# A change to a kernel

A Trainium2 kernel in raw Bass. Each change is traced through the code before it is run; then its result is given, and at the end why.

## The inputs

From the reference program:

~~~python
D_MODEL = 1024
BATCH = 1
SEQ = 512
DEPTH = 1
GRID_W = 64
N_Q_HEADS = 16
N_KV_HEADS = 4
HEAD_DIM = 64
ROPE_THETA = 10000.0
Q_BLOCK = 128
SSD_EXPAND = 2
D_INNER = SSD_EXPAND * D_MODEL
SSD_HEAD_DIM = 64
N_SSD_HEADS = D_INNER // SSD_HEAD_DIM
N_SSD_GROUPS = 4
D_STATE = 128
D_CONV = 5
CHUNK = 128
D_FF = 4 * D_MODEL
EPS = 1e-6
ATTN_Q_DIM = N_Q_HEADS * HEAD_DIM
ATTN_KV_DIM = N_KV_HEADS * HEAD_DIM
CONV_DIM = D_INNER + 2 * N_SSD_GROUPS * D_STATE
D_IN_PROJ = ATTN_Q_DIM + 2 * ATTN_KV_DIM + CONV_DIM + D_INNER + 2 * N_SSD_HEADS + 2 * D_MODEL
DEPTH_2 = 2
N_A = max(1, DEPTH_2 // 2)
N_B = DEPTH_2 - N_A
D_RNN = 1280
RNN_BLOCKS = 10
RNN_BW = D_RNN // RNN_BLOCKS
CONV_WIDTH = 4
LRU_C = 8.0
N_HEADS = 8
QK_NOPE = 128
QK_ROPE = 64
V_DIM = 128
KV_RANK = 256
Q_RANK = 384
ATTN_SCALE = (QK_NOPE + QK_ROPE) ** -0.5
_drawn_inputs = setup_inputs
def setup_inputs(seed=0):
    out = dict(first_inputs(seed))
    for name, value in second_inputs(seed + 1).items():
        if name != "x":
            out[name + "_2"] = value
    return out
def setup_inputs(seed=0):
    import zlib
    import numpy as np
    out = dict(_drawn_inputs(seed))
    spreads = {}
    factors = {'norm1_w': 8.0,
     'norm2_w': 5.822,
     'q_norm_w': 8.0,
     'k_norm_w': 8.0,
     'conv_b': 8.0,
     'ssd_D': 8.0,
     'ssd_norm_w': 8.0,
     'norm_a_2': 4.027,
     'b_rg_2': 8.0,
     'b_ig_2': 8.0,
     'norm_kv_2': 8.0,
     'kv_norm_2': 8.0,
     'norm_b_2': 8.0,
     'q_norm_2': 8.0,
     'final_norm_2': 2.839}
    for name, (base, spread) in spreads.items():
        noise = np.random.default_rng([zlib.crc32(name.encode()), seed]).standard_normal(out[name].shape)
        drawn = base * np.exp(spread * noise) if base else spread * noise
        out[name] = __import__('jax').numpy.asarray(drawn.astype(out[name].dtype))
    for name, factor in factors.items():
        out[name] = (out[name] * factor).astype(out[name].dtype)
    return out
~~~

## The kernel

This version passes the check below. Parts that the changes do not touch are left out, as marked.

~~~python
from contextlib import ExitStack
import concourse.bass as bass
from concourse import mybir
F32 = mybir.dt.float32
F32R = mybir.dt.float32r
BF16 = mybir.dt.bfloat16
ALU = mybir.AluOpType
ACT = mybir.ActivationFunctionType
AX = mybir.AxisListType.X
P = 128
D_MODEL, SEQ = 1024, 512
N_Q, N_KV, HD = 16, 4, 64
# ... lines 13 to 21 left out
NCH = SEQ // P
# ... lines 23 to 196 left out
        elif _k < POOLED.get(_name, 0):
            _p += _k > 0
            SQ_USED.append(("pool", max(_p, POOL_AT[_name] + 1)))
        else:
            _s += 1
            SQ_USED.append(("pe", _s))
    SUM_AT[_name] = _s
ADA_W = 2 * D_MODEL
ADA_G = 3
HALF_W = ADA_W // 2
ROW_GROUPS = 4
SUM_GROUPS = 4
ROW_W = HALF_W // ROW_GROUPS
PART_W = HALF_W // 4
PART_KT = PART_W // P
N_PARTS = 4
SWAP = [i ^ 16 for i in range(32)]
def slab_of(name):
    return TILES[name][1] // BPS
LAST_IN_BANK0 = [n for n in TILES if BANK_OF[n][0] == 0 and n in QK_AT or n == ("ga", N_EARLY - 2) and BANK_OF[n][0] == 0][-1]
LAST_TILE = {}
for _name in TILES:
    _, _at, _b = TILES[_name]
    for _s in range(_at // BPS, (_at + _b - 1) // BPS + 1):
        LAST_TILE[_s] = TILES[_name][0]
class Steps:
    def __init__(self, eng, sem):
        self.eng, self.sem, self.n = eng, sem, 0
    def __call__(self, ins):
        ins.then_inc(self.sem, 1)
        self.n += 1
    def settle(self, behind=0):
        self.eng.wait_ge(self.sem, self.n - behind)
def build(nc, d):
    with ExitStack() as ctx:
        stack = [ctx]
        def sb(name, shape, dt=F32):
            return stack[-1].enter_context(nc.sbuf_tensor(name, shape, dt))
        def sem(name):
            return ctx.enter_context(nc.semaphore(name))
        class Arena:
            def __enter__(self):
                stack.append(ExitStack())
# ... lines 240 to 245 stand in the diff
        xF = sb("x_stream", [P, KT, SEQ])
# ... lines 247 to 262 stand in the diff
            return prm[:, a:a + n]
        modc, gain1, gain2 = small[:, 0:48], small[:, 48:56], small[:, 56:64]
        csl, cth, eps = small[:, 64:72], small[:, 72:80], small[:, 80:81]
# ... lines 266 to 272 stand in the diff
            with Arena():
                piece = [sb(f"ada_piece{b}", [P, 2, HALF_W]) for b in range(KT)]
            with Arena():
                csB = sb("cs_rows", [P, 4, SEQ])
                Ex = sb("C_decayed", [P, 4, SEQ])
                Dm = sb("M", [P, 4, SEQ])
                XS = [sb(n, [P, NCH, P]) for n in ("X_state_f", "X_state_b", "X_tok")]
                BF = [sb(f"B_feat{b}", [P, SEQ]) for b in range(2)]
                CF = [sb(f"C_feat{b}", [P, SEQ]) for b in range(2)]
                BT = sb("B_tok", [P, NCH, P])
                prev = sb("states", [P, 2, 3, P])
                xsF = [sb(f"x_feat{b}", [P, SEQ]) for b in range(2)]
                R2 = 2 * N_SSD
                dtT, csT, aT, wS, decB, dtw = (sb(n, [P, NCH, R2]) for n in ("dt", "cs", "a", "dt_decay", "chunk_decay",
                                                                              "dt_work"))
                dtx = sb("dt_work2", [P, NCH, R2])
                lnT, lnCs = dtx, sb("log_dt_minus_cs", [P, NCH, R2])
                dtF = Dm[:, 1, :]
                csF = Dm[0:R2, 0, :]
            with Arena():
                rope1 = sb("rope1_table", [P, 2, SEQ])
                kHL = [sb(f"k_hi_over_lo{g}", [P, SEQ], F32R) for g in range(N_KV)]
                kH = [sb(f"k_hi{g}", [HD + 1, SEQ], F32R) for g in range(N_KV)]
                qHH = [sb(f"q_hi_twice{b}", [P, SEQ], F32R) for b in range(Q_RING)]
                qL = [sb(f"q_lo{b}", [HD + 1, SEQ], F32R) for b in range(Q_RING)]
                vv = sb("v_and_ones", [P, NCH, N_KV, HD + 1])
                PT = sb("probs", [P, NCH, SEQ])
                inv_den = [sb(f"inverse_sum{b}", [P, NCH]) for b in range(2)]
                qF = sb("q_full", [P, QT, SEQ])
                std_last = sq_sum
            with Arena():
                cH, cL = sb("c_hi", [P, KT, SEQ], F32R), sb("c_lo", [P, KT, SEQ], F32R)
                piece2 = [sb(f"ada2_piece{b}", [P, ADA_W]) for b in range(2)]
                acc2 = [sb(f"ada2_acc{b}", [P, ADA_W]) for b in range(2)]
        with Arena():
            xacc = [sb(f"xb_conv{b}", [P, SEQ]) for b in range(XB)]
            xH = [sb(f"xb_hi{b}", [P, SEQ], F32R) for b in range(XB)]
            xL = [sb(f"xb_lo{b}", [P, SEQ], F32R) for b in range(XB)]
            t2 = sb("tanh_half_log_a", [P, RT, SEQ])
            xbi = sb("gated_x", [P, RT, SEQ])
            yH = [sb(f"y_hi{b}", [P, SEQ], F32R) for b in range(RT - KT)]
            yL = [sb(f"y_lo{b}", [P, SEQ], F32R) for b in range(RT - KT)]
            root_v = [sb(f"root{b}", [P, SEQ]) for b in range(2)]
            sil = [sb(f"gate_silu{b}", [P, SEQ]) for b in range(2)]
            yF = sb("y_full", [P, SEQ])
        with Arena():
# ... lines 319 to 332 left out
        bank = [ctx.enter_context(nc.psum_tensor(f"bank{i}", [P, SEQ], F32)) for i in range(8)]
        PST = CB = bank[2]
        XT, STF, STB, YP = bank[3:7]
        M, S, OP, DEN = bank[3:5], bank[5:7], bank[7], bank[4]
# ... lines 337 to 343 left out
        ROW, OQ, OT = bank[0], (bank[7], bank[1]), bank[2]
# ... lines 345 to 363 left out
        hiA, hiB, hiC, hiY, hiK, hiX = (sem(f"hi_{n}") for n in "ABCYKX")
        rdyA, rdyB, rdyC, rdyY, rdyK, rdyX = (sem(f"ready_{n}") for n in "ABCYKX")
        dt_turned = sem("dt_turned")
        sp_x, sp_e = sem("softplus_arg"), sem("softplus_exp")
        a_ready, cs_done, cs_ev, tot_e, cs_sb, cs_dram = (sem(n) for n in ("dt_a", "cs_psum", "cs_tok", "decay_arg",
                                                                           "cs_rows_sb", "cs_rows_dram"))
        wdec, decb = sem("decay_state"), sem("decay_chunk")
        dt_floor, ln_ready, lncs_ready, raw_exp, exp_masked, x_kept = (sem(n) for n in (
            "dt_floor", "log_dt", "log_dt_minus_cs", "exponents", "exponents_masked", "x_by_token"))
        csb_in, e_ready, ed_ready = sem("cs_in"), sem("C_decay"), sem("M_exp")
        conv_th, conv_done, z_th = sem("conv_tanh"), sem("conv_done"), sem("z_tanh")
        xt_done, xs_sc, bt_done, bt_ev, cb_done = (sem(n) for n in ("x_turned", "x_scaled", "B_turned", "B_tok",
                                                                           "CB_psum"))
        m_ready, ce_ready, st_done, rec_done = sem("M_ready"), sem("CE_ready"), sem("states_psum"), sem("states_run")
        y_done, yz_ready = sem("y_psum"), sem("y_gated")
        k_ready, q_ready, fills = sem("k_ready"), sem("q_ready"), sem("fills")
        swapped, rot_step, rope_done = sem("halves_swapped"), sem("rotation_product"), sem("roped")
        turned = sem("pair_turned")
        qk_done, exp_done, pv_done, o_ev = sem("scores"), sem("probs"), sem("pv"), sem("attn_out")
        mx_done, mx_red, rows_done, row_ready = sem("max_scores"), sem("max_taken"), sem("max_row"), sem("max_row_in_q")
        mrg = sem("merged")
        lam_e, lam_l = sem("lam_exp"), sem("lam_ln")
        c20, rg_th, ig_th, t2_done, xbi_done, s_done, xbs_done = (sem(n) for n in (
            "conv2_first", "rg_tanh", "ig_tanh", "tanh_half", "gated_x", "sqrt_done", "gated_x_scaled"))
        xb_scaled, gt_scaled = sem("xb_scaled"), sem("gt_scaled")
        p_ready, a_exp, am1_done, a_full = (sem(n) for n in ("decay_variance", "decay", "decay_minus_one", "decay_full"))
        g_th = sem("gate_tanh")
        ck_x = sem("c_normed")
        kr_ready, kn_hi, qr_ready, qn_hi, gh_th = (sem(n) for n in (
            "krope", "kn_hi", "qrope", "qn_hi", "gate2_tanh"))
        qk2, exp2, pv2, o2, mxd2, mxr2, rows2, row2, yb = (sem(n) for n in (
            "scores2", "probs2", "pv2", "attn2_out", "max2_scores", "max2_taken", "max2_row", "max2_row_in_q", "attn2_gated"))
        fin_ready = sem("final_ready")
        lat_scaled, gh_scaled = sem("latent_scaled"), sem("gate2_scaled")
        den_added, den_done = sem("probs_added"), sem("denominator")
        rope2_in = sem("rope2_in")
        def wait_tile(eng, name):
            eng.wait_ge(gemm_done, TILES[name][0] + 1)
        def wait_evac(eng, name):
            b, used = BANK_OF[name]
            eng.wait_ge(evac[b], used + 1)
        def gb(name):
            return bank[BANK_OF[name][0]]
        def inc_evac(ins, name):
# ... lines 408 to 415 stand in the diff
            return by_token("fin")[:, half * NCH // 2:(half + 1) * NCH // 2]
        block = ctx.enter_context(nc.Block())
        @block.sync
        def _(sp):
            for n, dst in (("prm", prm), ("cst", cst), ("cstb", cstb)):
                sp.dma_start(dst[:, :], d[n]).then_inc(s_in, 16)
            for half in range(2):
                k = slice(half * KT // 2, (half + 1) * KT // 2)
                sp.dma_start(xF[:, k, :], d["x"][:, k, :]).then_inc(s_x[half], 16)
            for p in range(KT):
                sp.dma_start(piece[p][:, :, :], d["ada"][p].rearrange("p (k n) -> p k n", k=2)).then_inc(ada_in[p], 16)
                if p == KT // 2:
                    sp.dma_start(raw[0][:, :], d["ws"][0]).then_inc(w_in[0], 16)
            for s in range(1, RAW_RING):
                sp.dma_start(raw[s][:, :], d["ws"][s]).then_inc(w_in[s], 16)
            sp.dma_start(tbc[:, :], d["tb"].partition_broadcast(P)).then_inc(s_rates, 16)
            whole = (N_SLABS - RAW_RING + 1) // RAW_RING * RAW_RING
            with sp.Fori(RAW_RING, whole, RAW_RING) as s0:
                for b in range(RAW_RING):
                    sp.wait_ge(lo_done, s0 + (b - RAW_RING + 1))
                    sp.dma_start(raw[b][:, :], d["ws"][bass.ds(s0 + b, 1)].rearrange("o p n -> (o p) n"))\
                        .then_inc(w_in[b], 16)
            for s in range(whole, N_SLABS):
                sp.wait_ge(lo_done, s - RAW_RING + 1)
                sp.dma_start(raw[s % RAW_RING][:, :], d["ws"][s]).then_inc(w_in[s % RAW_RING], 16)
            out = d["out"].rearrange("k p n -> p k n")
            for half, step in ((0, 2), (1, 1)):
                w = token_half(half)
                for m in range(0, KT, step):
                    sp.wait_ge(fin_ready, half * KT + m + step)
                    sp.dma_start(out[:, m:m + step, w], xF[:, m:m + step, w]).then_inc(s_out, 16)
            sp.wait_ge(s_out, 16 * (KT + KT // 2))
        @block.gpsimd
        def _(pool):
            def fill_attention():
                parts = [(vv[:, :, :, HD:HD + 1], 1.0)]
                parts += [(r32(kH[g][HD:HD + 1, :]), 1.0) for g in range(N_KV)]
                for n, (part, value) in enumerate(parts):
                    nc.gpsimd.memset(part, value).then_inc(fills, 1)
                    pool.wait_ge(fills, n + 1)
            def add_square(norm, k):
                n, step = STAT_AT[norm][0] + k, POOL_AT[norm] + k - 1
                pool.wait_ge(sq_ready, n + 1)
# ... lines 459 to 508 left out
            def fold_low(n):
# ... lines 510 to 512 left out
                nc.gpsimd.tensor_tensor(halves[1][:, :, 1, :], halves[0][:, :, 1, :], r32(halves[1][:, :, 0, :]), ALU.subtract)\
                    .then_inc(lo_done, 1)
            def low(n, done):
                b = n % RING
                pool.wait_ge(hi_done, done)
                nc.gpsimd.tensor_tensor(wlo[b][:, :], raw[n % RAW_RING][:, :], r32(whi[b][:, :]), ALU.subtract)\
# ... lines 519 to 549 left out
        def _(act):
# ... lines 551 to 727 left out
            def max_row(h):
                act.wait_ge(rows_done, h + 1)
                A(qL[h % Q_RING][HD:HD + 1, :], ROW[0:1, :], ACT.Copy, scale=-1.0).then_inc(row_ready, 1)
# ... lines 731 to 804 left out
            for m in range(KT):
                hi_upto(slab_of(("wo", m)) + AHEAD)
                if m == KT - 1:
                    A(small[:, 81:82], eps, ACT.Sqrt)
# ... lines 809 to 863 left out
            def roots(first, count):
# ... lines 865 to 873 left out
                for n in range(first, first + count):
                    A(t2[:, n, :], t2[:, n, :], ACT.Identity, bias=ones[:, 0:1]).then_inc(a_full, 1)
# ... lines 876 to 959 left out
            def max_row2(h):
                act.wait_ge(rows2, h + 1)
                A(qrL[h % 2][QK_ROPE:QK_ROPE + 1, :], M[0][0:1, :], ACT.Copy, scale=-1.0).then_inc(row2, 1)
# ... lines 963 to 1000 left out
            A(small[:, 81:82], eps, ACT.Sqrt)
# ... lines 1002 to 1019 left out
        def _(pe):
# ... lines 1021 to 1086 left out
            def sum_squares(src, first, last):
                for c in range(NCH):
                    ins = mm(PST[:, c:c + 1], src[:, c * P:(c + 1) * P], ones[:, 0:1], start=(first and c == 0),
# ... lines 1090 to 1101 left out
            def qk_stat(name):
# ... lines 1103 to 1108 left out
                mm(PST[:, :], blk64, sq[n % 2][:, :], start=True, stop=True).then_inc(stat_mm, 1)
            def rows(norm):
                pe.wait_ge(rstd_ready, ROOT_AT[norm] + 1)
                r = by_token(norm)
                for c in range(NCH):
                    ins = nc.tensor.transpose(PST[:, c * P:(c + 1) * P], r[:, c:c + 1].broadcast_to([P, P]), ident)
# ... lines 1115 to 1118 left out
            def mod_sums(src, j):
# ... lines 1120 to 1122 left out
                for g in range(SUM_GROUPS):
                    r = slice(g * P // SUM_GROUPS, (g + 1) * P // SUM_GROUPS)
                    ins = mm(ADA[r, :], ones[:, r], src[:, g * SEQ:(g + 1) * SEQ], start=True, stop=True)
                ins.then_inc(mod_sum, 1)
            def turn_sums(j):
                pe.wait_ge(mod_kept, 1 + N_PARTS + j)
                for b in range(NCH):
                    ins = nc.tensor.transpose(ADA[:, b * P:(b + 1) * P], sums_row[:, b * P:(b + 1) * P], ident)
                ins.then_inc(ada_red, 1)
            def scale_piece(p):
                pe.wait_ge(ada_in[p], 16)
                for kk in range(2):
                    k = 2 * p + kk
                    for j in range(ROW_GROUPS):
                        r = slice(j * P // ROW_GROUPS, (j + 1) * P // ROW_GROUPS)
                        ins = mm(SCALE_ROWS[r, 0:ROW_W], csl[:, k:k + 1].broadcast_to([P, P // ROW_GROUPS]),
# ... lines 1139 to 1141 left out
            def shift_part(q):
# ... lines 1143 to 1147 left out
                for k in range(KT):
                    for j in range(PART_KT):
                        r = slice(j * P // PART_KT, (j + 1) * P // PART_KT)
                        ins = mm(SHIFT_ROWS[q % 2][r, 0:P], csl[:, k:k + 1].broadcast_to([P, P // PART_KT]),
                                 part[:, k, j * P:(j + 1) * P], start=(k == 0), stop=(k == KT - 1))
                ins.then_inc(mod_sum, 1)
            def turn_scale():
                pe.wait_ge(mod_kept, 1)
                for b in range(ROW_W // P):
                    ins = nc.tensor.transpose(SCALE_TURNED[:, b * P:(b + 1) * P], scale_rows[:, b * P:(b + 1) * P], ident)
                ins.then_inc(mod_turned, 1)
            def turn_shift(q):
# ... lines 1160 to 1162 left out
                nc.tensor.transpose(shift_turned[q], shift_rows[q], ident).then_inc(mod_turned, 1)
# ... lines 1164 to 1211 left out
            for dd, tri in ((0, trif), (1, trib)):
                r = slice(dd * N_SSD, (dd + 1) * N_SSD)
                mm(by_chunk[:, :, r], tri, aT[:, :, r], start=True, stop=True)
            for c in range(NCH):
                for dd, tri in ((0, trif), (1, trib)):
                    r = slice(dd * N_SSD, (dd + 1) * N_SSD)
                    mm(YP[r, c * P:(c + 1) * P], aT[:, c, r], tri, start=True, stop=True)
            ins = mm(STF[:, 0:NCH * R2], ones, aT[:, :, :].rearrange("p c r -> p (c r)"), start=True, stop=True)
# ... lines 1220 to 1230 left out
            for i in range(PAIRS):
# ... lines 1232 to 1236 left out
                for c in range(NCH):
                    ins = nc.tensor.transpose(XT[:, c * P:(c + 1) * P], xsF[i % 2][:, c * P:(c + 1) * P], ident)
                ins.then_inc(xt_done, 1)
                if pg == 0:
# ... lines 1241 to 1244 left out
                    for c in range(NCH):
                        ins = nc.tensor.transpose(STB[:, c * P:(c + 1) * P], BF[g % 2][:, c * P:(c + 1) * P], ident)
# ... lines 1247 to 1266 left out
                pe.wait_ge(x_kept, i + 1)
                pe.wait_ge(ce_ready, i + 1)
                pe.wait_ge(rec_done, i + 1)
                if i:
                    pe.wait_ge(yz_ready, i)
                halves = [slice(hh * HD, (hh + 1) * HD) for hh in range(2)]
                for c in range(NCH):
                    w = slice(c * P, (c + 1) * P)
                    for hh, hp in enumerate(halves):
                        mm(YP[hp, w], XS[2][:, c, hp], Dm[:, hh, w], start=True, stop=False)
                    if c:
                        for hh, hp in enumerate(halves):
                            ins = mm(YP[hp, w], prev[:, 0, c - 1, hp], Ex[:, hh, w], start=False, stop=(c == NCH - 1))
                    if c < NCH - 1:
                        for hh, hp in enumerate(halves):
                            ins = mm(YP[hp, w], prev[:, 1, c, hp], Ex[:, 2 + hh, w], start=False, stop=True)
                ins.then_inc(y_done, 1)
            pe.wait_ge(nfull, KT)
            for m in range(KT):
                mixer_tile(("so", N_GROUPS - 1, m), mid=(lambda: stat("ssd", PAIRS - 1)) if m == 0 else None)
            W2 = KVT * P
            def value_tiles():
                blk = list(weights(("v", 0)))
                for c in range(NCH):
                    start(("v", c))
                    for k in range(KT):
                        b, o = blk[KVT * k]
                        ins = split_mm(gb(("v", c))[:, 0:W2], aH[:, k, c * P:(c + 1) * P], aL[:, k, c * P:(c + 1) * P],
                                       whi[b][:, o:o + W2], wlo[b][:, o:o + W2], k == 0, k == KT - 1)
                    ins.then_inc(gemm_done, 1)
                    if c == 0:
                        qk_stat(QK[KVT])
            def scores_for_max(h, i):
                n = NCH * h + i
                if i == 0:
                    pe.wait_ge(q_ready, h + 1)
                    pe.wait_ge(k_ready, h // 4 + 1)
                if n >= 2:
                    pe.wait_ge(mx_red, n - 1)
                mm(M[i % 2][:, :], qHH[h % Q_RING][:, i * P:(i + 1) * P], kHL[h // 4][:, :], start=True,
                   stop=True).then_inc(mx_done, 1)
            def row_of_max(h):
                pe.wait_ge(mx_red, NCH * (h + 1))
# ... lines 1310 to 1316 stand in the diff
                if c == 0:
                    pe.wait_ge(row_ready, h + 1)
                    pe.wait_ge(fills, 1 + N_KV)
                n = NCH * h + c
                w = slice(c * P, (c + 1) * P)
                if n >= 2:
                    pe.wait_ge(exp_done, n - 1)
                mm(S[n % 2][:, :], kHL[g][:, w], qHH[b][:, :], start=True, stop=False)
                mm(S[n % 2][:, :], kH[g][:, w], qL[b][:, :], start=False, stop=True).then_inc(qk_done, 1)
            def values(h, c):
                pe.wait_ge(exp_done, NCH * h + c + 1)
                if c == 0 and h >= 2:
                    pe.wait_ge(o_ev, h - 1)
                W = HD + 1
                for i in range(NCH):
                    ins = mm(OQ[h % 2][:, i * W:(i + 1) * W], PT[:, c, i * P:(i + 1) * P], vv[:, c, h // 4, :],
                             start=(c == 0 and i == 0), stop=(c == NCH - 1 and i == NCH - 1))
                ins.then_inc(pv_done, 1)
            def turn_pair(u):
                pe.wait_ge(o_ev, 2 * (u + 1))
                if u:
                    pe.wait_ge(rdyB, PAIRS + u)
                for i in range(NCH):
                    ins = nc.tensor.transpose(OT[:, i * P:(i + 1) * P], t[4 + u % 2][:, i * P:(i + 1) * P], ident)
                ins.then_inc(turned, 1)
            def middle_of(n):
                if n and n != KVT + 1 and QK[n - 1] not in EARLY_IN_QK:
                    qk_stat(QK[n - 1])
                if n + 1 == len(QK):
                    wait_evac(pe, LAST_IN_BANK0)
                    row_of_max(0)
            for n, name in enumerate(QK):
                feature_tile(name, in_a, in_a_lo, mid=lambda: middle_of(n))
                if n == 0:
                    rows("ssd")
                if n == KVT:
                    value_tiles()
                if name in (("q", QT - 3), ("q", QT - 2)):
                    if name[1] == QT - 3:
                        pe.wait_ge(yz_ready, PAIRS)
                    for i in range(2):
                        scores_for_max(0, 2 * (name[1] - (QT - 3)) + i)
                if name == ("q", QT - 3):
# ... lines 1360 to 1457 left out
                    start(("vh", g, c))
                    w = slice(c * P, (c + 1) * P)
                    for k in range(CKT):
                        pe.wait_ge(rdyK, k + 1)
                        b, o = blk[VHEADS * k]
                        ins = split_mm(gb(("vh", g, c))[:, :], ckH[:, k, w], ckL[:, k, w],
                                       whi[b][:, o:o + w4], wlo[b][:, o:o + w4], k == 0, k == CKT - 1)
                    ins.then_inc(gemm_done, 1)
                    if (g, c) == (0, 1):
                        latent_squares(CQT)
            def key_tile(h):
                feature_tile(("kn", h), lambda k: ckH[:, k, :], lambda k: ckL[:, k, :])
            def query_rope_tile(u):
                feature_tile(("qr", u), lambda k: cqH[:, k, :], lambda k: cqL[:, k, :], (rdyK, CKT))
            def query_tile(h):
                feature_tile(("qn", h), lambda k: cqH[:, k, :], lambda k: cqL[:, k, :], (rdyK, CKT))
            def scores_for_max2(h, i):
                n = NCH * h + i
                b = h % 2
                if i == 0:
                    pe.wait_ge(kr_ready, 1)
                    pe.wait_ge(kn_hi, h + 1)
                    if h:
                        pe.wait_ge(qr_ready, h + 1)
                    else:
                        pe.wait_ge(tap_done, FIRST_ROPE + 3)
                    pe.wait_ge(qn_hi, h + 1)
                    if h:
                        pe.wait_ge(row2, h)
                if i == 1 and h >= 2:
                    pe.wait_ge(o2, h - 1)
                if n >= 2:
                    pe.wait_ge(mxr2, n - 1)
                w, keys = slice(i * P, (i + 1) * P), (i + 1) * P
                out = M[i % 2][:, 0:keys]
                mm(out, qnH[b][:, w], knH[b][:, 0:keys], start=True, stop=False)
                if i % 2:
                    before = slice((i - 1) * P, i * P)
                    mm(M[0][:, before], identb, mask_qk, start=False, stop=True).then_inc(mxd2, 1)
                    mm(M[1][:, w], identb, mask_qk, start=False, stop=False)
                ins = mm(out, qrHH[b][:, w], krHL[:, 0:keys], start=False, stop=(i % 2 == 1))
                if i % 2:
                    ins.then_inc(mxd2, 1)
# ... lines 1501 to 1507 stand in the diff
                pe.wait_ge(row2, h + 1)
                pe.wait_ge(qr_ready, h + 1)
                wait_evac(pe, ("kn", h))
                wait_evac(pe, ("qn", h))
                for c in range(NCH):
                    n = NCH * h + c
                    w, q = slice(c * P, (c + 1) * P), slice(c * P, SEQ)
                    if n >= 2:
                        pe.wait_ge(exp2, n - 1)
                    out = S[n % 2][:, q]
                    mm(out, knH[b][:, w], qnH[b][:, q], start=True, stop=False)
                    if c % 2:
                        before = slice((c - 1) * P, c * P)
                        mm(S[0][:, before], identb, mask_kq, start=False, stop=True).then_inc(qk2, 1)
                        mm(S[1][:, w], identb, mask_kq, start=False, stop=False)
                    mm(out, knH[b][:, w], qnL[b][:, q], start=False, stop=False)
                    mm(out, knL[b][:, w], qnH[b][:, q], start=False, stop=False)
                    mm(out, krHL[:, w], qrHH[b][:, q], start=False, stop=False)
                    ins = mm(out, krH[:, w], qrL[b][:, q], start=False, stop=(c % 2 == 1))
                    if c % 2:
                        ins.then_inc(qk2, 1)
            def values2(h, c):
                pe.wait_ge(exp2, NCH * h + c + 1)
                if c == 0 and h:
                    pe.wait_ge(o2, h)
                q = slice(c * P, SEQ)
                mm(OP[:, q], vm[:, c, h % VHEADS, :], PT2[:, c, q], start=(c == 0), stop=(c == NCH - 1)).then_inc(pv2, 1)
            def denominator(h):
                pe.wait_ge(den_added, (NCH - 1) * (h + 1))
                if h + 1 < N_HEADS:
                    pe.wait_ge(mxr2, NCH * (h + 2))
                mm(DEN[:, 0:P], ones, PT2[:, 0, 0:P], start=True, stop=True)
                mm(DEN[:, P:SEQ], ones, den_sum[:, P:SEQ], start=True, stop=True).then_inc(den_done, 1)
            values_tiles(0)
            key_tile(0)
            rows("cq")
            feature_tile(("gh", 0), in_b, in_b_lo)
            query_rope_tile(0)
            query_tile(0)
            def half_of_maxima(h, half):
                for i in (2 * half, 2 * half + 1):
                    scores_for_max2(h, i)
            feature_tile(("gh", 1), in_b, in_b_lo, mid=lambda: half_of_maxima(0, 0))
# ... lines 1551 to 1579 left out
                if (h + 1) % VHEADS == 0 and h + 1 < N_HEADS:
                    values_tiles((h + 1) // VHEADS)
            output_pair(2, KT)
            for m in range(2, KT - 2):
                feature_tile(("ob", m), in_a, in_a_lo)
            def half_tile(name, half, mid):
                w, blocks = token_half(half), TILES[name][2]
                for k, (b, o) in enumerate(weights(name)):
                    ins = split_mm(gb(name)[:, w], whi[b][:, o:o + P], wlo[b][:, o:o + P], in_a(k)[:, w], in_a_lo(k)[:, w],
                                   k == 0, k == blocks - 1)
                    if k == blocks // 2 - 1:
                        mid()
                ins.then_inc(gemm_done, 1)
            def half_sums(src, half, first, last):
                for c in range(NCH // 2):
                    t0 = half * SEQ // 2 + c * P
                    ins = mm(HALF_SUMS[half][:, c:c + 1], src[:, t0:t0 + P], ones[:, 0:1], start=(first and c == 0),
                             stop=(last and c == NCH // 2 - 1))
                return ins
            def half_stat(half, m):
                n0 = STAT_AT["fin"][0]
                if m == KT - 2:
                    pe.wait_ge(sq_added, POOL_AT["fin"] + KT - 3)
                    half_sums(sq_sum, half, True, False)
                pe.wait_ge(sq_ready, n0 + m + 1 + 2 * half)
                half_sums(sq[(n0 + m) % 2], half, False, m == KT - 1).then_inc(stat_mm, 1)
            def half_rows(half):
                pe.wait_ge(rstd_ready, ROOT_AT["fin"] + 1 + half)
                r = roots_of_half(half)
                for c in range(NCH // 2):
                    ins = nc.tensor.transpose(HALF_ROWS[half][:, c * P:(c + 1) * P], r[:, c:c + 1].broadcast_to([P, P]), ident)
                ins.then_inc(rows_ready, 1)
            for m in (KT - 2, KT - 1):
                start(("ob", m))
            half_tile(("ob", KT - 2), 0, lambda: None)
            half_tile(("ob", KT - 1), 0, lambda: half_stat(0, KT - 2))
            half_tile(("ob", KT - 2), 1, lambda: half_stat(0, KT - 1))
            half_rows(0)
            half_tile(("ob", KT - 1), 1, lambda: half_stat(1, KT - 2))
            half_stat(1, KT - 1)
            half_rows(1)
        @block.vector
        def _(ve):
# ... lines 1623 to 1632 stand in the diff
            ve.wait_ge(c_th, 1)
            v(V.tensor_scalar(csl, cth, 0.5, 0.5, ALU.mult, ALU.add))
            v.settle()
            V.tensor_tensor(csl, csl, col("c", 0, KT), ALU.mult).then_inc(c_ready, 1)
            ve.wait_ge(c_ready, 1)
            def ada_add(p, into):
                k = p % KT
                src = piece2[p % 2]
                ve.wait_ge(ada2_in[p % 2], 16 * ((p - KT) // 2 + 1))
                if k == 0:
                    V.tensor_scalar(into[:, :], src[:, :], csl[:, 0:1], None, ALU.mult).then_inc(ada_acc, 1)
                else:
                    ve.wait_ge(ada_acc, p - KT)
                    V.scalar_tensor_tensor(into[:, :], src[:, :], csl[:, k:k + 1], into[:, :], ALU.mult,
                                           ALU.add).then_inc(ada_acc, 1)
            def ada_finish(j):
                ve.wait_ge(ada_red, j)
                w = slice(2 * KT * j, 2 * KT * (j + 1))
                sums = ADA[:, :].rearrange("p (b g r) -> p g b r", b=NCH, g=SUM_GROUPS)[:, :, :, 0]
                V.tensor_tensor(modc[:, w].rearrange("p (g b) -> p g b", g=SUM_GROUPS), sums,
                                col("bada", 2 * KT * j, 2 * KT).rearrange("p (g b) -> p g b", g=SUM_GROUPS), ALU.add)\
                    .then_inc(mod_ready, 1)
                ve.wait_ge(mod_ready, j)
            def inverse(norm):
                ve.wait_ge(std_ready, ROOT_AT[norm] + 1)
                V.reciprocal(by_token(norm), by_token(norm)).then_inc(rstd_ready, 1)
            def wait_rows(norm):
                ve.wait_ge(rows_ready, ROOT_AT[norm] + 1)
            def norm_split(n0, gain, hi, lo, hi_sem, hi0, rdy, shift=None):
                def low(k):
                    ve.wait_ge(hi_sem, hi0 + k + 1)
                    if shift is None:
                        ins = V.tensor_tensor(lo[:, k, :], t[k % 2][:, :], r32(hi[:, k, :]), ALU.subtract)
                    else:
                        ins = V.scalar_tensor_tensor(lo[:, k, :], t[k % 2][:, :], shift(k), r32(hi[:, k, :]), ALU.add,
                                                     ALU.subtract)
                    ins.then_inc(rdy, 1)
                for k in range(KT):
                    if k >= 2:
                        low(k - 2)
                        ve.wait_ge(rdy, hi0 + k - 1)
                    V.scalar_tensor_tensor(t[k % 2][:, :], xF[:, k, :], gain(k), PST[:, :], ALU.mult, ALU.mult)\
                        .then_inc(nfull, 1)
# ... lines 1676 to 1678 left out
            def gain_low(norm, k, lo, hi, hi_sem, hi0, rdy):
                ve.wait_ge(hi_sem, hi0 + k + 1)
                V.scalar_tensor_tensor(lo[:, k, :], xF[:, k, :], col(norm, k), r32(hi[:, k, :]), ALU.mult, ALU.subtract)\
# ... lines 1682 to 1704 left out
            def low_a(k):
                ve.wait_ge(nfull, k + 1)
                ve.wait_ge(hiA, k + 1)
                V.scalar_tensor_tensor(aL[:, k, :], xF[:, k, :], modc[:, k:k + 1], r32(aH[:, k, :]), ALU.add, ALU.subtract)\
# ... lines 1709 to 1711 left out
            v.settle()
# ... lines 1713 to 1729 left out
            def log1p(e, z, z2, p, inv):
                v(V.tensor_scalar(inv, e, 2.0, None, ALU.add))
                v.settle()
                v(V.reciprocal(inv, inv))
                v.settle()
                v(V.scalar_tensor_tensor(z, e, 2.0, inv, ALU.mult, ALU.mult))
                v.settle()
                v(V.scalar_tensor_tensor(z2, z, 0.25, z, ALU.mult, ALU.mult))
                v.settle()
                v(V.tensor_scalar(p, z2, 1.0 / (2 * LOG_TERMS + 1), None, ALU.mult))
                v.settle()
                for k in range(LOG_TERMS - 1, 0, -1):
                    v(V.scalar_tensor_tensor(p, p, 1.0 / (2 * k + 1), z2, ALU.add, ALU.mult))
                    v.settle()
                v(V.scalar_tensor_tensor(p, p, 1.0, z, ALU.add, ALU.mult))
                v.settle()
            def conv_taps(name):
# ... lines 1747 to 1750 left out
                else:
# ... lines 1752 to 1754 left out
                    v.settle()
                for n, j in enumerate((0, 1, 3, 4)):
# ... lines 1757 to 1761 left out
                    if n < 3:
                        v(ins)
                        v.settle()
# ... lines 1765 to 1779 left out
            bias = tbc[:, None, 0:R2].broadcast_to([P, NCH, R2])
# ... lines 1781 to 1787 left out
            for c in halves:
                v.settle(0 if c.start else 1)
                V.scalar_tensor_tensor(dtw[:, c, :], x_arg[:, c, :], -1.0, dtT[:, c, :], ALU.mult, ALU.min).then_inc(sp_x, 1)
            def log1p_by_halves(e, z, z_kept, z2, p, inv):
                def both(op, ready=lambda half: v.settle(1)):
# ... lines 1793 to 1805 left out
            for c in halves:
                v.settle(1)
                v(V.scalar_tensor_tensor(x_arg[:, c, :], x_arg[:, c, :], 0.0, wS[:, c, :], ALU.max, ALU.add))
            ve.wait_ge(sp_e, 3)
            for c in halves:
                v.settle(0 if c.start else 1)
                V.scalar_tensor_tensor(aT[:, c, :], x_arg[:, c, :], -1.0, tbc[:, None, R2:2 * R2].broadcast_to([P, NCH // 2, R2]),
# ... lines 1813 to 1820 left out
            v.settle()
# ... lines 1822 to 1830 left out
            v.settle()
# ... lines 1832 to 1840 left out
            def gated_low(i):
                ve.wait_ge(hiB, i + 1)
                ve.wait_ge(yz_ready, i + 1)
                V.scalar_tensor_tensor(bL[:, i % KT, :], t_yz[i % 2], w05[:, i:i + 1], r32(bH[:, i % KT, :]), ALU.mult,
                                       ALU.subtract).then_inc(rdyB, 1)
            for i in range(PAIRS):
# ... lines 1847 to 1851 left out
                for n, (buf, tab, dd) in enumerate(((XS[0], wS, 0), (XS[1], wS, 1))):
                    h0 = dd * N_SSD + 2 * i
                    ins = V.tensor_tensor(buf[:, :, :].rearrange("p c (h d) -> p c h d", h=2), xt,
                                          tab[:, :, h0:h0 + 2, None].broadcast_to([P, NCH, 2, HD]), ALU.mult)
# ... lines 1856 to 1859 left out
                V.tensor_tensor(Ex[:, :, :], Ex[:, :, :], CF[g % 2][:, None, :].broadcast_to([P, 4, SEQ]), ALU.mult)\
# ... lines 1861 to 1867 left out
                for n in (1, 2):
                    v.settle()
# ... lines 1870 to 1889 left out
                V.tensor_tensor(Dm[:, 0:2, :], Dm[:, 0:2, :], CB[:, None, :].broadcast_to([P, 2, SEQ]), ALU.mult)\
# ... lines 1891 to 1909 left out
                v.settle()
# ... lines 1911 to 1918 left out
            def rotated(name):
                ve.wait_ge(rot_step, 2 * (QK_AT[name] + 1))
                v(V.tensor_tensor(t[3][:, :], t[3][:, :], t[2][:, :], ALU.add))
                v.settle()
# ... lines 1923 to 1930 left out
            def turn_k(j):
# ... lines 1932 to 1934 left out
                for hh in range(2):
# ... lines 1936 to 1940 left out
                    else:
                        v(ins)
                        v.settle()
                    v(V.tensor_copy(kHL[g][0:HD, :], t[2][0:HD, :]))
                    v(V.tensor_copy(kH[g][0:HD, :], t[2][0:HD, :]))
                    v.settle()
                    V.tensor_tensor(kHL[g][HD:P, :], t[2][0:HD, :], r32(kHL[g][0:HD, :]), ALU.subtract).then_inc(k_ready, 1)
# ... lines 1948 to 1952 left out
            def split_q(h):
# ... lines 1954 to 1959 left out
                v.settle()
                V.tensor_tensor(qL[b][0:HD, :], qF[own, u, :], r32(qHH[b][own, :]), ALU.subtract).then_inc(q_ready, 1)
            def share(h):
# ... lines 1963 to 1970 left out
                v.settle()
                V.tensor_tensor(out, o[:, :, 0:HD], inv[:, :, None].broadcast_to([P, NCH, HD]), ALU.mult).then_inc(o_ev, 1)
            def split_pair(u):
                ve.wait_ge(hiB, PAIRS + u + 1)
                V.tensor_tensor(bL[:, u, :], OT[:, :], r32(bH[:, u, :]), ALU.subtract).then_inc(rdyB, 1)
            def max_of(h, i):
# ... lines 1977 to 1979 left out
                V.tensor_reduce(mx[h % 2][:, i:i + 1], M[i % 2][:, :], AX, ALU.max).then_inc(mx_red, 1)
# ... lines 1981 to 2016 left out
            for m in range(KT):
# ... lines 2018 to 2020 left out
                v.settle()
# ... lines 2022 to 2031 left out
                v.settle()
# ... lines 2033 to 2035 left out
                V.scalar_tensor_tensor(cL[:, m, :], out[:, :], 0.5, r32(cH[:, m, :]), ALU.mult, ALU.subtract)\
# ... lines 2037 to 2050 left out
            v.settle()
# ... lines 2052 to 2055 left out
            def recurrence_rates():
# ... lines 2057 to 2060 left out
                v.settle()
                v(V.tensor_scalar(nsp2, e, 4.0, None, ALU.mult))
                V.tensor_scalar(nsp, e, 2.0, None, ALU.mult).then_inc(lam_e, 1)
            for f in range(FQ):
                if f == 1:
                    recurrence_rates()
                for m in range(KT):
# ... lines 2068 to 2071 left out
                    v.settle()
                    ve.wait_ge(hiB, 24 + n + 1)
                    V.tensor_tensor(bL[:, m, :], full[:, :], r32(bH[:, m, :]), ALU.subtract).then_inc(rdyB, 1)
# ... lines 2075 to 2098 left out
            def conv_taps2(n):
                name, out = ("xb", n), xacc[n % XB]
                ve.wait_ge(c20, n + 1)
                for j in range(3):
# ... lines 2103 to 2105 left out
                    if j < 2:
                        v(ins)
                        v.settle()
                    else:
                        inc_evac(ins, name)
            def conv_low(n):
# ... lines 2112 to 2115 left out
                V.tensor_tensor(xL[n % XB][:, :], xacc[n % XB][:, :], r32(xH[n % XB][:, :]), ALU.subtract).then_inc(rdyX, 1)
# ... lines 2117 to 2128 left out
            def gate_y(n):
# ... lines 2130 to 2132 left out
                v.settle()
                inc_evac(V.tensor_tensor(yF[:, :], gb(name)[:, :], xbi[:, n, :], ALU.mult), name)
            def y_low(n):
# ... lines 2136 to 2142 left out
                V.scalar_tensor_tensor(lo, yF[:, :], 0.5, r32(hi), ALU.mult, ALU.subtract).then_inc(rdy, 1)
# ... lines 2144 to 2195 left out
            v(V.memset(r32(krH[QK_ROPE:QK_ROPE + 1, :]), 1.0))
            def compress(norm, gain, n0, tiles, lo):
                def low(i):
                    ve.wait_ge(hiK, n0 + i + 1)
                    hi = (ckH if lo is ckL else cqH)[:, i, :]
                    V.tensor_tensor(lo[:, i, :], t[i % 2][:, :], r32(hi), ALU.subtract).then_inc(rdyK, 1)
# ... lines 2202 to 2212 left out
            def turn_halves(rows):
                v.settle()
                v(V.stream_shuffle(turned_q[rows, :], t[1][rows, :], SWAP))
                v.settle()
# ... lines 2217 to 2222 left out
            def rope_key():
                ve.wait_ge(rope2_in, 32)
                ve.wait_ge(rdyK, CKT)
                v.settle()
# ... lines 2227 to 2229 left out
                v.settle()
                v(V.tensor_copy(krHL[0:R, :], t[0][0:R, :]))
                v(V.tensor_copy(krH[0:R, :], t[0][0:R, :]))
                v.settle()
                V.tensor_tensor(krHL[R:P, :], t[0][0:R, :], r32(krHL[0:R, :]), ALU.subtract).then_inc(kr_ready, 1)
                ve.wait_ge(kr_ready, 1)
            def rope_queries(u):
# ... lines 2237 to 2242 left out
                if u:
                    v(ins)
                    v.settle()
# ... lines 2246 to 2257 left out
            def key_low(h):
                b = h % 2
                ve.wait_ge(kn_hi, h + 1)
                inc_evac(V.tensor_tensor(knL[b][:, :], gb(("kn", h))[:, :], r32(knH[b][:, :]), ALU.subtract), ("kn", h))
            def query_low(h):
                b = h % 2
                ve.wait_ge(qn_hi, h + 1)
                inc_evac(V.tensor_tensor(qnL[b][:, :], gb(("qn", h))[:, :], r32(qnH[b][:, :]), ALU.subtract), ("qn", h))
            def query_rope(h):
# ... lines 2267 to 2273 left out
                v.settle()
                V.tensor_tensor(qrL[b][0:R, :], t[0][own, :], r32(qrHH[b][own, :]), ALU.subtract).then_inc(qr_ready, 1)
            def first_query_rope_low():
                ve.wait_ge(tap_done, FIRST_ROPE + 3)
                V.tensor_tensor(qrL[0][0:R, :], t[0][0:R, :], r32(qrHH[0][0:R, :]), ALU.subtract).then_inc(qr_ready, 1)
            def max2_of(h, which=range(NCH)):
                for i in which:
# ... lines 2281 to 2283 left out
                    V.tensor_reduce(mx[h % 2][:, i:i + 1], M[i % 2][:, 0:(i + 1) * P], AX, ALU.max).then_inc(mxr2, 1)
# ... lines 2285 to 2288 left out
            def split_head(h):
                ve.wait_ge(hiA, 4 * KT + h + 1)
                V.scalar_tensor_tensor(aL[:, h, :], t[2][:, :], 0.5, r32(aH[:, h, :]), ALU.mult, ALU.subtract)\
# ... lines 2292 to 2303 left out
            for h in range(N_HEADS):
# ... lines 2305 to 2321 left out
                v.settle()
# ... lines 2323 to 2353 left out
def kernel(x, c, w_ada, b_ada, norm1_w, norm2_w, w_in, q_norm_w, k_norm_w, conv_w, conv_b, A_log, dt_bias, ssd_D,
# ... lines 2355 to 2418 left out
    cst = np.concatenate([r == s, r <= s, r >= s, np.ones((P, P)), blk], axis=1).astype(f32)
# ... lines 2420 to 2438 left out
    inputs = {
        "prm": prm, "cst": cst, "cstb": cstb, "ws": stream, "rope1": rope1, "rope2": rope2,
# ... lines 2441 to 2452 left out
~~~

## The check

Each version is built for the chip and then run in the instruction-level simulator with its race detector on. The run must end, and the outputs must be finite and agree with the reference within bounds. A version can fail by a data race, a semaphore race, a deadlock, NaN or inf, wrong values, a read of memory that it has not written, or a refusal by the build. The simulator fills memory that was never written with NaN and refuses most reads of bytes that still belong to an earlier tile.

## Change 1, to the kernel above

~~~diff
--- before.py
+++ after.py
@@ -240,6 +240,8 @@
                 return self
             def __exit__(self, *e):
                 stack.pop().close()
+        def r32(ap):
+            return ap.bitcast(F32)
         raw = [sb(f"w_raw{b}", [P, SLAB]) for b in range(RAW_RING)]
         whi = [sb(f"w_hi{b}", [P, SLAB], F32R) for b in range(RING)]
         wlo = [sb(f"w_lo{b}", [P, SLAB], F32R) for b in range(RING)]
@@ -247,16 +249,19 @@
         aH, aL = sb("a_hi", [P, KT, SEQ], F32R), sb("a_lo", [P, KT, SEQ], F32R)
         bH, bL = sb("b_hi", [P, KT, SEQ], F32R), sb("b_lo", [P, KT, SEQ], F32R)
         prm = sb("params", [P, N_PRM])
-        cst = sb("consts", [P, 5 * P])
+        with Arena():
+            cst = sb("consts", [P, 5 * P])
+        ident_r, cst_rest = sb("identity_rounded", [P, P], F32R), sb("consts_behind", [P, 4 * P])
         cstb = sb("consts_bf16", [P, 3 * P], BF16)
         tbc = sb("dt_bias_and_A_log", [P, 4 * N_SSD])
-        small = sb("small", [P, 320])
+        small = sb("small", [P, 312])
         t = [sb(f"tmp{i}", [P, SEQ]) for i in range(6)]
         sq = [sb(f"sq{i}", [P, SEQ]) for i in range(2)]
         sq_sum = sb("square_sum", [P, SEQ])
         std, rstd, rs_ssd = sb("std", [P, SEQ]), sb("rstd", [P, SEQ]), sb("rstd_ssd", [P, SEQ])
         roots = sb("roots_by_token", [P, NCH * len(TOKEN_NORMS)])
-        ident, trif, trib, ones, blk64 = (cst[:, i * P:(i + 1) * P] for i in range(5))
+        trif, trib, ones, blk64 = (cst[:, i * P:(i + 1) * P] for i in range(1, 5))
+        ident = r32(ident_r[:, :])
         identb, mask_kq, mask_qk = (cstb[:, i * P:(i + 1) * P] for i in range(3))
         def col(name, i=0, n=1):
             a = PCOL[name][0] + i
@@ -266,7 +271,8 @@
         w05, cwh, hbr = small[:, 82:98], small[:, 98:242], small[:, 242:262]
         nsp, lt = small[:, 262:272], small[:, 272:312]
         nsp2 = lt[:, 0:RT]
-        mx = [small[:, 312:316], small[:, 316:320]]
+        maxima = sb("maxima", [P, 2 * NCH], F32R)
+        mx = [maxima[:, 0:NCH], maxima[:, NCH:2 * NCH]]
         with Arena():
             ga_early = sb("gates_early", [P, N_EARLY, SEQ])
             fold = ga_early[:, N_EARLY - 1, 0:FOLDED]
@@ -408,8 +414,6 @@
             ins.then_inc(evac[BANK_OF[name][0]], 1)
         def by_token(norm):
             return roots[:, NCH * ROOT_AT[norm]:NCH * (ROOT_AT[norm] + 1)]
-        def r32(ap):
-            return ap.bitcast(F32)
         def token_half(half):
             return slice(half * SEQ // 2, (half + 1) * SEQ // 2)
         def roots_of_half(half):
@@ -1310,7 +1314,7 @@
                 if h:
                     pe.wait_ge(row_ready, h)
                 for i in range(NCH):
-                    ins = nc.tensor.transpose(ROW[:, i * P:(i + 1) * P], mx[h % 2][:, i:i + 1].broadcast_to([P, P]), ident)
+                    ins = mm(ROW[0:1, i * P:(i + 1) * P], mx[h % 2][:, i:i + 1], ident_r[:, :], start=True, stop=True)
                 ins.then_inc(rows_done, 1)
             def scores(h, c):
                 g, b = h // 4, h % Q_RING
@@ -1501,7 +1505,7 @@
             def row_of_max2(h):
                 pe.wait_ge(mxr2, NCH * (h + 1))
                 for i in range(NCH):
-                    ins = nc.tensor.transpose(M[0][:, i * P:(i + 1) * P], mx[h % 2][:, i:i + 1].broadcast_to([P, P]), ident)
+                    ins = mm(M[0][0:1, i * P:(i + 1) * P], mx[h % 2][:, i:i + 1], ident_r[:, :], start=True, stop=True)
                 ins.then_inc(rows2, 1)
             def scores2(h):
                 b = h % 2
@@ -1623,10 +1627,12 @@
             v = Steps(ve, v_step)
             V = nc.vector
             ve.wait_ge(s_in, 48)
+            v(V.tensor_copy(ident_r[:, :], cst[:, 0:P]))
             v(V.memset(eps, EPS))
             v(V.tensor_scalar(cwh, prm[:, PCOL["cw"][0]:PCOL["cw"][0] + 6 * 24], 0.5, None, ALU.mult))
             v(V.tensor_scalar(w05, col("ssdn", 0, PAIRS), 0.5, None, ALU.mult))
             V.tensor_scalar(hbr, prm[:, PCOL["brg"][0]:PCOL["brg"][0] + 2 * RT], 0.5, None, ALU.mult).then_inc(vec_prep, 1)
+            v.settle()
             V.tensor_tensor(fold, ident[:, 0:FOLDED], ident[:, FOLDED:P], ALU.add).then_inc(vec_prep, 1)
             V.scalar_tensor_tensor(lt[:, 0:RT], col("lam", 0, RT), -1.0, col("lam", 0, RT), ALU.mult, ALU.min)\
                 .then_inc(lam_e, 1)
~~~

### Trace

1. The hunks in order.
 - `r32` moves above the allocations; its body is unchanged.
 - `cst` [128, 640] F32 is allocated in an `Arena` that closes at once; `ident_r` [128, 128] F32R and `cst_rest` [128, 512] follow.
 - `small` goes from 320 to 312 columns.
 - `ident` becomes `r32(ident_r[:, :])`; `trif`, `trib`, `ones`, `blk64` stay slices 1 to 4 of `cst`.
 - `maxima` [128, 8] F32R takes over `mx[0]` and `mx[1]`.
 - `row_of_max` (bank 0) and `row_of_max2` (bank 3) each swap four transposes for four matmuls into partition 0.
 - The vector prologue gains `tensor_copy(ident_r, cst[:, 0:P])` and one `v.settle()`. No semaphore is added.

2. Space and aliasing. `cst` held 5·128·4 = 2560 bytes per partition. After the arena closes, `ident_r` (512 bytes) and `cst_rest` (2048 bytes) cover exactly 2560. `small` loses 32 bytes and `maxima` takes 32, so the total does not grow. The layout intends `ident_r` to lie on `cst[:, 0:P]`, and `cst_rest` keeps the other four matrices from being given away. Using a buffer after its arena closes is the kernel's established form: `piece` and `csB` are used in the block in the same way. The stack form of the allocator puts `ident_r` at the start of `cst`; if it lay elsewhere, the copy would still fill it.

3. Are the constants behind the identity destroyed? The only new write on those bytes is `V.tensor_copy(ident_r[:, :], cst[:, 0:P])`, bytes 0 to 511. `cst_rest` is named nowhere else in the diff. `ones` starts at byte 1536 and is outside the copy.

4. Is the in-place copy safe? The Trainium skill's Vector page warns that a single-source op in a 2-port mode goes wrong when output partially overlaps input. Here the two coincide element for element: each port writes element k only from element k. No later element is read from a location already replaced by another one. Its values are 0 and 1, exact in either format.

5. Who can read `ident` before the copy ends? The vector engine waits for `s_in` 48, which covers the three 16-increments of `prm`, `cst`, `cstb`. The copy is step 1 of `v`; memset, `cwh` and `w05` are steps 2 to 4. The new `v.settle()` waits for `v_step` ≥ 4, and only then does `V.tensor_tensor(fold, ident[:, 0:FOLDED], ...)` issue. That closes the same-engine read-after-write, which the DRAIN alone would not.

6. The same question for TensorE. `turn_scale` waits for `mod_kept` 1, which keeps sums of `scale_piece`; these multiply by `csl`. `csl` is written after the settle and announced by `c_ready`. The printed matmul thus depends on data produced behind the copy. `rows(norm)` waits for `rstd_ready`, raised by `inverse` on the vector engine, again issued after the settle. `XT`, `STB`, `OT` and `turn_sums` transposes come much later in the same chains. TensorE's start-up lines are left out; nothing printed shows a use of `ident` ordered by `s_in` alone.

7. Does the new settle block? All four counted steps precede it on the same queue and need only `s_in`. `vec_prep` still receives its two increments in the same order. Nothing circular arises.

8. The new matmul's algebra: `lhsT` is `mx[h % 2][:, i:i + 1]`, K = 128, M = 1; the moving operand is `ident_r`, K = 128, N = 128. `lhsT.T @ rhs` is [1, 128], matching `ROW[0:1, i * P:(i + 1) * P]`. For i = 0 columns 0 to 127, for i = 3 columns 384 to 511: all inside one 2 KiB bank. Both operands are F32R in SBUF, the output is fp32 PSUM at partition 0. The pairing of F32R with F32R is already used in `mm(M[i % 2][:, :], qHH..., kHL...)`. One stationary column is new for F32R; the skill states only that float32r forces the column group, with the cleared bits following the written quadrants.

9. Do the four `start=True` flags spoil one another? Each clears the bits of bank × quadrant 0, not data, and then overwrites its own 128 columns. No column is accumulated twice, so earlier columns survive.

10. Does anyone read partitions 1 to 127, which are no longer written? `A(qL[...][HD:HD + 1, :], ROW[0:1, :], ...)` and `A(qrL[...], M[0][0:1, :], ...)` read partition 0 only. The next scores into M[0] begin with `start=True` (i = 0: columns 0:128; i = 2: 0:384) over all 128 partitions, so stale bits in quadrants 1 to 3 do not matter.

11. Waits around the rows. For h = 0 `row_of_max` waits for `mx_red` 4, for h = 1 8 and `row_ready` 1, for h = 15 64 and `row_ready` 15. `row_of_max2` waits for `mxr2` 4, 20 and 32 at h = 0, 4, 7. `ins.then_inc` remains on the fourth matmul, and TensorE matmuls complete in order. `scores_for_max2(h, 0)` still waits for `row2` before rewriting M[0].

12. Does rounding the maximum change values? `V.tensor_reduce(mx..., AX, ALU.max)` now writes F32R. Before, the row was rounded anyway on the copy with scale −1 into `qL`/`qrL`, both F32R. Rounding twice to the same format gives the same number. The multiplication by 1 and sum with zeros add nothing, given finite maxima. All four columns are written before the row reads them.

13. Legality of the reduce. The output is 4 bytes wide in SBUF, input fp32 from PSUM. The operation is a maximum, which accumulates no rounding error, so a refusal for low-precision accumulation would lack its reason; the skill does not say how the builder treats F32R there. Writing it as F32R and copying the identity into an F32R tensor gives both matmul operands a rounding producer.

14. Weighing. No ordering, count or shape fault appears. The riskiest new access is the overwrite of the identity bytes beneath its readers; `v.settle()` before `fold` and the `csl` chain behind `c_ready` close it. What remains is a builder objection to the F32R maximum or the one-column stationary operand. The version should pass.

Verdict before the run: it passes the check (chance of passing: 79 in 100).

### Result

The version passed the check. It also gave the right result on a Trainium2 chip.

## Why change 1 passed

A near version read memory that it had not written, or went out of bounds:

~~~text
RuntimeError: Attempt to read data for sbuf tensor consts (id: 30) accessed memory that's potentially conflicting with
  - identity_rounded (line 234, 
~~~

From that version to this one:

~~~diff
--- before.py
+++ after.py
@@ -241,4 +241,6 @@
             def __exit__(self, *e):
                 stack.pop().close()
+        def r32(ap):
+            return ap.bitcast(F32)
         raw = [sb(f"w_raw{b}", [P, SLAB]) for b in range(RAW_RING)]
         whi = [sb(f"w_hi{b}", [P, SLAB], F32R) for b in range(RING)]
@@ -259,5 +261,6 @@
         std, rstd, rs_ssd = sb("std", [P, SEQ]), sb("rstd", [P, SEQ]), sb("rstd_ssd", [P, SEQ])
         roots = sb("roots_by_token", [P, NCH * len(TOKEN_NORMS)])
-        ident, trif, trib, ones, blk64 = (cst[:, i * P:(i + 1) * P] for i in range(5))
+        trif, trib, ones, blk64 = (cst[:, i * P:(i + 1) * P] for i in range(1, 5))
+        ident = r32(ident_r[:, :])
         identb, mask_kq, mask_qk = (cstb[:, i * P:(i + 1) * P] for i in range(3))
         def col(name, i=0, n=1):
@@ -412,6 +415,4 @@
         def by_token(norm):
             return roots[:, NCH * ROOT_AT[norm]:NCH * (ROOT_AT[norm] + 1)]
-        def r32(ap):
-            return ap.bitcast(F32)
         def token_half(half):
             return slice(half * SEQ // 2, (half + 1) * SEQ // 2)
@@ -1627,5 +1628,5 @@
             V = nc.vector
             ve.wait_ge(s_in, 48)
-            v(V.tensor_copy(ident_r[:, :], ident))
+            v(V.tensor_copy(ident_r[:, :], cst[:, 0:P]))
             v(V.memset(eps, EPS))
             v(V.tensor_scalar(cwh, prm[:, PCOL["cw"][0]:PCOL["cw"][0] + 6 * 24], 0.5, None, ALU.mult))
~~~

The riskiest place is the shared memory. `cst` is allocated in an `Arena` that closes at once, so `identity_rounded` takes the first 512 bytes per partition of `consts`, and `V.tensor_copy(ident_r[:, :], cst[:, 0:P])` makes those bytes belong to `ident_r`. What keeps the change right is `ident = r32(ident_r[:, :])`: every later use of `ident` reads the bytes under their new owner. The copy is the one printed read of that slice through `cst`, and it runs before its own write. `v.settle()` then orders the copy before `fold`.

The other constants, `trif` to `blk64`, are still read through `cst`, on bytes under `cst_rest`. No printed line writes `cst_rest`, and the passing run raised no objection to those reads.

The near version left `ident` a slice of `cst`. Its message names a read of `consts` that conflicts with `identity_rounded`. The copy reads the same `cst` bytes in both versions, and the passing one is accepted, so the refused read is likely a later `ident` read, such as the one for `fold`. The near diff adds no `settle`, so order was not the difference. The message and the passing run together suggest the rule: most reads through the old tensor are refused on bytes that an overlapping tensor has since written; allocating `cst_rest` over the other constants alone did not cause a refusal. The values there, 0 and 1, would likely match on a chip; no chip run of that version is shown.

The trace in hindsight. The forecast was right, but the trace closed the main risk only in part. Steps 2 to 5 established the overlap, the exact in-place copy and the order before `fold`.

Step 14 is false where it says "`v.settle()` before `fold` and the `csl` chain behind `c_ready` close it": order was not enough, since the near version kept the `settle` and was refused. Step 1 listed the new `ident`, but no step used it as the closing line.

Step 6 rests partly on left-out TensorE waits, and step 12's dtype of `qrL` is not printed. Step 13's open doubt about the builder refusing an F32R maximum, and step 8's about the one-column F32R stationary operand, are settled for these instructions by the pass.

To carry over. When a new tensor is laid over bytes of one whose arena has closed, check for each later read which tensor's name it uses, besides whether it is ordered after the overwriting write.
